# A change to a kernel

A Trainium2 kernel in raw Bass. Each change is traced through the code before it is run; then its result is given, and at the end why.

## The inputs

From the reference program:

~~~python
D_MODEL = 1024
BATCH = 1
SEQ = 1024
DEPTH = 1
N_META = 16
HEAD_DIM = 64
ATTN_HEADS = 8
ATTN_WIDTH = ATTN_HEADS * HEAD_DIM
CONV_WIDTH = D_MODEL - ATTN_WIDTH
CONV_GROUPS = CONV_WIDTH // HEAD_DIM
CONV_K = 3
BLOCK_Q = 128
N_EXPERT_GROUPS = 4
EXPERTS_PER_GROUP = 8
N_EXPERTS = N_EXPERT_GROUPS * EXPERTS_PER_GROUP
TOP_K = 2
D_EXPERT = 512
EXPERT_BLOCK = 128
EPS = 1e-6
MASK_VALUE = -1e30
SPLIT_SIZES = (ATTN_WIDTH, ATTN_WIDTH, ATTN_WIDTH, ATTN_HEADS, CONV_WIDTH, CONV_WIDTH, CONV_WIDTH)
PROJ_COLS = sum(SPLIT_SIZES)
SPLIT_POINTS = tuple(int(p) for p in np.cumsum(SPLIT_SIZES)[:-1])
kernel_name = "hymba_fox_shortconv_hiermoe_block"
_drawn_inputs = setup_inputs
def setup_inputs(seed: int = 0) -> dict:
    key = jax.random.key(seed)
    ks = jax.random.split(key, 20)
    def nrm(k, shape, scale):
        return jax.random.normal(k, shape, jnp.float32) * scale
    return {
        "x": nrm(ks[0], (BATCH, SEQ, D_MODEL), 1.0),
        "meta_tokens": nrm(ks[1], (N_META, D_MODEL), 1.0),
        "norm_mix_g": 1.0 + nrm(ks[2], (DEPTH, D_MODEL), 0.02),
        "w_in": nrm(ks[3], (DEPTH, D_MODEL, PROJ_COLS), D_MODEL ** -0.5),
        "b_forget": jax.random.uniform(ks[4], (DEPTH, ATTN_HEADS), jnp.float32, 1.0, 5.0),
        "q_norm_g": 1.0 + nrm(ks[5], (DEPTH, HEAD_DIM), 0.02),
        "k_norm_g": 1.0 + nrm(ks[6], (DEPTH, HEAD_DIM), 0.02),
        "conv_w": nrm(ks[7], (DEPTH, CONV_K, CONV_WIDTH), CONV_K ** -0.5),
        "attn_out_g": 1.0 + nrm(ks[8], (DEPTH, ATTN_WIDTH), 0.02),
        "conv_out_g": 1.0 + nrm(ks[9], (DEPTH, CONV_WIDTH), 0.02),
        "w_out": nrm(ks[10], (DEPTH, D_MODEL, D_MODEL), D_MODEL ** -0.5),
        "norm_ffn_g": 1.0 + nrm(ks[11], (DEPTH, D_MODEL), 0.02),
        "w_router_group": nrm(ks[12], (DEPTH, D_MODEL, N_EXPERT_GROUPS), D_MODEL ** -0.5),
        "b_router_group": nrm(ks[13], (DEPTH, N_EXPERT_GROUPS), 0.01),
        "w_router_expert": nrm(ks[14], (DEPTH, D_MODEL, N_EXPERTS), D_MODEL ** -0.5),
        "b_router_expert": nrm(ks[15], (DEPTH, N_EXPERTS), 0.01),
        "w_gate": nrm(ks[16], (DEPTH, N_EXPERTS, D_MODEL, D_EXPERT), D_MODEL ** -0.5),
        "w_up": nrm(ks[17], (DEPTH, N_EXPERTS, D_MODEL, D_EXPERT), D_MODEL ** -0.5),
        "w_down": nrm(ks[18], (DEPTH, N_EXPERTS, D_EXPERT, D_MODEL), D_EXPERT ** -0.5),
    }
def setup_inputs(seed=0):
    import zlib
    import numpy as np
    out = dict(_drawn_inputs(seed))
    spreads = {}
    factors = {'q_norm_g': 3.452,
     'k_norm_g': 3.147,
     'attn_out_g': 3.227,
     'conv_out_g': 3.105,
     'norm_ffn_g': 2.898,
     'b_router_group': 6.689,
     'b_router_expert': 5.342}
    for name, (base, spread) in spreads.items():
        noise = np.random.default_rng([zlib.crc32(name.encode()), seed]).standard_normal(out[name].shape)
        drawn = base * np.exp(spread * noise) if base else spread * noise
        out[name] = __import__('jax').numpy.asarray(drawn.astype(out[name].dtype))
    for name, factor in factors.items():
        out[name] = (out[name] * factor).astype(out[name].dtype)
    return out
~~~

## The kernel

This version passes the check below. Parts that the changes do not touch are left out, as marked.

~~~python
import concourse.bass as bass
from concourse import mybir
from contextlib import ExitStack
F32 = mybir.dt.float32
BF16 = mybir.dt.bfloat16
I32 = mybir.dt.int32
U32 = mybir.dt.uint32
F32R = mybir.dt.float32r
ALU = mybir.AluOpType
ACT = mybir.ActivationFunctionType
AX = mybir.AxisListType
P = 128
D = 1024
KT = D // P
T = 1024
NT = T // P
META = 16
KEYS = T + META
H = 8
HD = 64
AW = H * HD
CW = D - AW
CT = CW // P
PAIRS = H // 2
UNITS = PAIRS * T // P
BIG = 3e38
NG = 4
NE = 32
EG = NE // NG
F = 512
FT = F // P
EPS = 1e-6
NEG = -1e30
MAX_OVER = 2 * T // P - 1
COLS = NE + MAX_OVER + 11
LAST = NE + MAX_OVER + 3
HALF = 64
FIXED = 2
NOWHERE = 1 << 20
WC = 8 + NE
STEPS = T // P
TABC = STEPS * NE
TABW = TABC + 8
DEAL, RUN = 16, P // 16
VC = AW // 2
CT_AT, V_FIRST = 3, 5
HH = H // 2
COL_V = 2 * AW
COL_B = 3 * AW + H
COL_C, COL_H = COL_B + CW, COL_B + 2 * CW
BASE = 16512
class Plan:
    def __init__(self, nc, at, end):
        self.nc, self.at, self.end = nc, at, end
    def __call__(self, name, shape, dt=F32):
        n = 1
        for s in shape[1:]:
            n *= s
        size = n * (2 if dt == BF16 else 4)
        t = self.nc.alloc_sbuf_tensor_at(name, list(shape), dt, offset=self.at)
        self.at += -(-size // 32) * 32
        assert self.at <= self.end, (name, self.at, self.end)
        return t
def first_step(r):
    return PAIRS * r + PAIRS + 2
PE_EXTRA = {(0, "a"): "N", (0, "d"): "M", (1, "c"): "W0", (1, "d"): "W1", (2, "c"): "U0", (2, "d"): "U1",
            (3, "c"): "L", (3, "d"): "LT", (5, "b"): "G"}
META_STEP = UNITS - PAIRS - 2
DVE_EXTRA = {(-1, "d"): "SQ", (0, "a"): "O", (0, "b"): "N", (1, "a"): "A", (1, "b"): "AL", (1, "d"): "W0",
             (2, "a"): "W1", (2, "b"): "U2", (2, "d"): "U0", (3, "a"): "U1", (3, "d"): "L", (4, "a"): "LT",
             (4, "d"): "RT", (5, "c"): "G", (6, "c"): "GT"}
FOLLOWS = {"G": "S"}
ACT_EXTRA = {(0, "b"): "ASQ", (1, "a"): "ARS", (1, "b"): "AH", (2, "a"): "URS", (2, "d"): "U0", (5, "d"): "GE"}
def extras_at(table, step, place):
    return [(kind, r) for r in reversed(range(NT)) for (rel, at), kind in table.items()
            if at == place and step == first_step(r) + rel and step < UNITS + 2]
R7, R6 = NT - 1, NT - 2
PE_TAIL = [("N", R7), ("M", R7), ("W0", R7), ("G", R6), ("W1", R7), ("FIRST", R6), ("U0", R7), ("U1", R7), ("L", R7),
           ("LT", R7), ("G", R7), ("CNT", 0), ("FIRST", R7), ("KIND", 0)]
DVE_TAIL = [("O", R7), ("N", R7), ("LT", R6), ("A", R7), ("AL", R7), ("RT", R6), ("GL", 0), ("W0", R7),
# ... lines 81 to 86 stand in the diff
XJOBS.insert(XJOBS.index(("N", META_STEP // PAIRS - 1)) + 1, ("MS", NT - 1))
TAIL_FROM = len(XJOBS)
XJOBS += PE_TAIL + [("PLACE", 0)]
XTURN = {job: n for n, job in enumerate(XJOBS)}
def x_bank(job):
    if job == ("G", R6):
        return 2
    n = XTURN[job] - TAIL_FROM - (XTURN[job] > XTURN[("G", R6)])
    return 5 if n >= 0 and n % 2 == 0 else 7
def x_before(job):
    return max([n + 1 for n in range(XTURN[job]) if x_bank(XJOBS[n]) == x_bank(job)], default=0)
def ring_jobs():
    jobs = [("T", NT)] + [("T", t) for t in range(NT)]
    for c in range(CT):
        jobs += [("C", c), ("H", c), ("B", c)]
        if c:
            jobs.append(("R", c - 1))
    toks = [NT] + list(range(NT))
    jobs += [("V", NT, 1), ("V", 0, 1), ("R", CT - 1)] + [("V", t, 1) for t in range(1, NT)]
    jobs += [("Z", t, part) for part in range(2) for t in range(NT)]
    jobs.append(("CUM", 0))
    keys = [("K", t, part) for part in range(2) for t in toks]
    jobs += keys[:CT_AT + 1] + [("CT", 0)] + keys[CT_AT + 1:]
    values = [("V", t, 0) for t in toks]
    jobs += [("Q", t, 0) for t in range(NT)] + values[:V_FIRST]
    jobs += [("Q", t, 1) for t in range(NT)] + values[V_FIRST:]
    return jobs
JOBS = ring_jobs()
TURN = {job: n for n, job in enumerate(JOBS)}
def side(job):
    return TURN[job] % 2
def uses(job):
    return TURN[job] // 2 + 1
def width(i):
    return META + P * (i + 1)
def first_key(i):
    return META if width(i) > 1024 else 0
def turns(u):
    blocks = [(a, j) for a in range(2) for j in range(u // PAIRS + 2)]
    out = []
    while blocks:
        n = 4 if len(out) % 2 else 3
        out.append(blocks[:n])
        blocks = blocks[n:]
    return out
def turns_before(u, odd):
    return sum(len(turns(v)[odd::2]) for v in range(u))
def build(nc, x, meta, g_mix, w_in, b_forget, gq, gk, conv_w, g_attn, g_conv, w_out, g_ffn,
          w_rg, b_rg, w_re, b_re, w_gate, w_up, w_down, out):
    ctx = ExitStack()
    with ctx:
        def sem(name):
            return ctx.enter_context(nc.semaphore(name))
        top = BASE + 212864
        small = Plan(nc, BASE, BASE + 24000)
        ident = small("ident", [P, P])
        maskf = small("maskf", [P, P])
        tri = small("tri", [P, P])
        tris = small("tris", [P, P])
        ones = small("ones", [P, P])
        blockones = small("blockones", [P, P])
        iota128 = small("iota128", [P, P])
        ones64 = small("ones64", [P, P], F32R)
        sel = small("sel", [H, CT, P])
        l2 = small("l2", [P, H])
        l2T = small("l2T", [H, P])
        wr = small("wr", [P, KT, WC])
        gattnT = small("gattnT", [P, CT])
        gconvT = small("gconvT", [P, CT])
        convwT = small("convwT", [P, 3, CT])
        bf_b = small("bf_b", [P, H])
        gqk_b = small("gqk_b", [P, 2, HD])
        br_b = small("br_b", [P, WC])
        stat = small("stat", [P, 2, H])
        ms = small("ms", [P, 4])
        negmax = small("negmax", [P, 2, 2])
        rowsum = small("rowsum", [P, 2, H])
        iotag = small("iotag", [P, NE])
        lgt = small("lgt", [P, WC])
        top8 = small("top8", [P, 2, 8])
# ... lines 167 to 170 left out
        both = small("both", [P, NT, NE])
# ... lines 172 to 223 left out
        conv_parts = [[c_(f"w_{n}_{s}", [P, KT, 3 * P], F32R) for n in ("high", "low")] for s in range(2)]
# ... lines 225 to 253 left out
        z_parts = [[Plan(nc, qT_at + 4 * KT * 3 * P * (2 * s + m), kn_at)(f"wz_{n}_{s}", [P, CT, D // 2], F32R)
# ... lines 255 to 339 left out
        ps = ctx.enter_context(nc.psum_tensor("ps", [P, 8, 512], F32))
        OB = 6
        big = ps[:, :, :].rearrange("p b n -> p (b n)")
        def buf(job, width, rows=P):
# ... lines 344 to 365 left out
        zx_in = [[sem(f"zx_in_{part}_{n}") for n in range(2)] for part in range(2)]
        z_out = [[sem(f"z_out_{part}_{n}") for n in range(2)] for part in range(2)]
# ... lines 368 to 399 left out
        pt_made = sem("pt_made")
# ... lines 401 to 439 left out
        done_with = {m: [sem(f"done_with_{m}_{s}") for s in range(2)] for m in "gud"}
# ... lines 441 to 506 left out
        def _(sp):
# ... lines 508 to 600 left out
        def _(pool):
# ... lines 602 to 671 left out
            for n in (1, 0):
# ... lines 673 to 679 left out
                for h in range(H // 2):
                    own = half_ck[:, h, META:].rearrange("p (t k) -> p t k", k=P)
                    nc.gpsimd.tensor_tensor(own, own, maskf[:, :].unsqueeze(1).broadcast_to([P, NT, P]),
# ... lines 683 to 795 left out
        def _(pe):
            mm = nc.tensor.matmul
# ... lines 798 to 811 left out
            def three(o, lhs, rhs, k, last=KT - 1):
                (a_high, a_low), (b_high, b_low) = lhs, rhs
                mm(o, a_high, b_high, start=(k == 0), stop=False)
                mm(o, a_high, b_low, start=False, stop=False)
                return mm(o, a_low, b_high, start=False, stop=(k == last))
# ... lines 817 to 832 left out
            def conv_mean(c):
# ... lines 834 to 836 left out
                for j in range(2):
                    last = mm(ps[:, 3 * side(job) + j, :], blockones[:, :], ysq[:, 512 * j:512 * (j + 1)],
# ... lines 839 to 851 left out
            def turn_cum():
                job = ("CT", 0)
                start(job)
                wait_used(pe, ("CUM", 0))
                b0 = 3 * side(job)
                for t in range(NT):
                    nc.tensor.transpose(ps[0:H, b0 + t // 4, P * (t % 4):P * (t % 4 + 1)], cum[:, t, :], ident[:, :])
                done(job, nc.tensor.transpose(ps[0:H, b0 + 2, 0:META], cum[0:META, NT, :], ident[0:META, 0:META]))
            def turn_heads(n):
                kind, t, part = qk[n]
                if n >= 2:
                    pe.wait_ge(heads_out, n - 1)
                pe.wait_ge(kn_ready, n + 1)
                r = rows(t)
                for m in range(HH // 2):
                    last = nc.tensor.transpose(turned_heads(n)[:, P * m:P * m + r],
                                               kn[0:r, n % 2, 2 * m:2 * m + 2, :].rearrange("p h d -> p (h d)"),
                                               ident[0:r, 0:r])
                last.then_inc(heads_turned, 1)
            def scores(u):
                i, c = divmod(u, PAIRS)
                if u:
                    pe.wait_ge(scores_taken, 2 * u)
                for b in range(first_key(i), width(i), 512):
                    n = min(width(i) - b, 512)
                    for a in range(2):
                        o = 1024 * a + b - first_key(i)
                        half_rows = slice(HD * a, HD * (a + 1))
                        last = mm(big[:, o:o + n], qT[half_rows, c, P * i:P * (i + 1)],
                                  kT[half_rows, c, b:b + n], start=True, stop=True)
                        if b + n == width(i):
                            last.then_inc(scores_made, 1)
            def turn(u, g):
                blocks = turns(u)[g]
                pe.wait_ge(probs_ready, 2 * u + 1 + blocks[-1][0])
                earlier = turns_before(u, g % 2) + g // 2
                if earlier:
                    pe.wait_ge(pt_out[g % 2], earlier)
                for m, (a, j) in enumerate(blocks):
                    at = max(0, META + P * (j - 1))
                    last = nc.tensor.transpose(turn_buf(g, len(blocks))[:, P * m:P * (m + 1)],
                                               probs[:, u % 2, a, at:at + P], ident[:, :])
                last.then_inc(pt_made, 1)
            def times_v(u, part, parts):
                i, c = divmod(u, PAIRS)
                if part == 0:
                    if c == 0 and i:
                        pe.wait_ge(o_taken, i)
                    for odd in range(2):
                        pe.wait_ge(pt_out[odd], turns_before(u + 1, odd))
                n = i + 2
                for j in range(n * part // parts, n * (part + 1) // parts):
                    r, t = (META, NT) if j == 0 else (P, j - 1)
                    for a in range(2):
                        h = 2 * c + a
                        m = a * n + j
                        last = mm(ps[HD * a:HD * (a + 1), OB, P * c:P * (c + 1)], v[0:r, t, HD * h:HD * (h + 1)],
                                  pT[u % 2][0:r, P * m:P * (m + 1)], start=(j == 0), stop=(j == n - 1))
                if part == parts - 1:
                    last.then_inc(pv_done, 1)
            def extra(kind, i):
                job = (kind, i)
                if x_before(job):
                    pe.wait_ge(x_used, x_before(job))
                b0 = x_bank(job)
                if kind == "N":
                    pe.wait_ge(l2_ready, i + 1)
                    last = nc.tensor.transpose(ps[0:H, b0, 0:P], l2[:, :], ident[:, :])
                elif kind == "M":
                    wait_x_used(pe, ("N", i))
                    for c in range(CT):
                        mm(ps[:, b0, P * c:P * (c + 1)], sel[:, c, :], l2T[:, :], start=(c == 0), stop=False)
                    pe.wait_ge(asq_ready, i + 1)
                    last = mm(ps[:, b0, :], blockones[:, :], asq[:, :], start=False, stop=True)
                elif kind in ("W0", "W1"):
                    j = int(kind[1])
                    pe.wait_ge(aTl_ready, i + 1)
                    if i == 0:
                        pe.wait_ge(wol_ready, CT)
                    for k in range(CT):
                        last = three(ps[:, b0, :], [a[:, k, :] for a in (aTh, aTl)],
                                     [w[:, k, 512 * j:512 * (j + 1)] for w in (woh, wol)], k, CT - 1)
                elif kind in ("U0", "U1"):
                    if kind == "U0" and i == R7:
                        pe.wait_ge(u2_first_half, 1)
                    else:
                        pe.wait_ge(u2_ready, i + 1)
                    for m in range(KT // 2):
                        k = KT // 2 * int(kind[1]) + m
                        last = nc.tensor.transpose(ps[:, b0, P * m:P * (m + 1)], u2[:, P * k:P * (k + 1)],
                                                   ident[:, :])
                elif kind == "L":
                    wait_x_used(pe, ("U1", i))
                    for k in range(KT):
                        last = mm(ps[0:WC, b0, 0:P], wr[:, k, :], u2T[:, k, :], start=(k == 0), stop=(k == KT - 1))
                elif kind == "LT":
                    wait_x_used(pe, ("L", i))
                    last = nc.tensor.transpose(ps[:, b0, 0:WC], lgc[:, :], ident[0:WC, 0:WC])
                elif kind == "MS":
                    for a in range(2):
                        if a:
                            pe.wait_ge(first_meta, 1)
                        half_rows = slice(HD * a, HD * (a + 1))
                        for c in range(PAIRS):
                            last = mm(ps[:, b0, META * (2 * c + a):META * (2 * c + a + 1)],
                                      qT[half_rows, c, P * i:P * (i + 1)], kT[half_rows, c, 0:META],
                                      start=True, stop=True)
                        if a == 0:
                            last.then_inc(first_meta, 1)
                elif kind == "G":
                    pe.wait_ge(both_ready, i + 1)
                    mm(ps[:, b0, 0:NE], tris[:, :], both[:, i, :], start=True, stop=False)
                    last = mm(ps[:, b0, 0:NE], ones[:, :], prev[:, i, :], start=False, stop=True)
                elif kind == "FIRST":
                    pe.wait_ge(routing_operands, i - R6 + 1)
                    for k in range(2):
                        last = mm(ps[:, b0, 0:FIXED], rank_hot[:, k, :], first_code[:, k, :],
                                  start=(k == 0), stop=(k == 1))
                elif kind == "CNT":
                    last = mm(ps[0:NE, b0, 0:1], prev[:, NT, :], ones[:, 0:1], start=True, stop=True)
                elif kind == "KIND":
                    pe.wait_ge(routing_operands, 3)
                    mm(ps[0:NE, b0, 0:3], tris[0:NE, 0:NE], kinds[:, :], start=True, stop=True)
                    last = mm(ps[0:NE, b0, 3:6], ones[0:NE, 0:NE], kinds[:, :], start=True, stop=True)
                else:
                    pe.wait_ge(routing_operands, 4)
                    for n in range(STEPS):
                        last = mm(ps[0:1, b0, 0:COLS], codes[:, n:n + 1], placehot[:, n, :],
                                  start=(n == 0), stop=(n == STEPS - 1))
                last.then_inc(x_made, 1)
            def stream(bank, n):
# ... lines 983 to 988 stand in the diff
            for t in toks[-2:]:
                wait_used(pe, ("T", t))
            for c in range(CT):
                channels("C", c)
                channels("H", c)
                channels("B", c)
                if c == 1:
                    pe.wait_ge(consts, 2)
                if c:
                    conv_mean(c - 1)
            for n, t in enumerate(toks):
                tokens(("V", t, 1), CT)
                if n == 1:
                    conv_mean(CT - 1)
            pe.wait_ge(conv_l_ready, CT)
            for part in range(2):
                for t in range(NT):
                    job = ("Z", t, part)
                    start(job)
                    for k in range(CT):
                        if t == 0 and k % (CT // 2) == 0:
                            pe.wait_ge(chunk_low, 2 * (Z0 + part) + k // (CT // 2) + 1)
                        last = three(ps[:, 3 * side(job), :],
                                     [c_[:, k, P * t:P * (t + 1)] for c_ in (conv_h, conv_l)],
                                     [w[:, k, :] for w in chunk_parts[Z0 + part]], k, CT - 1)
                    done(job, last)
            job = ("CUM", 0)
            start(job)
            pe.wait_ge(lf_ready, 1)
            mm(ps[:, 3 * side(job), 0:(NT + 1) * H], tri[:, :], lf[:, :, :].rearrange("p t h -> p (t h)"),
               start=True, stop=False)
            done(job, mm(ps[:, 3 * side(job), 0:(NT + 1) * H], ones[:, :],
                         facc[:, :, :].rearrange("p t h -> p (t h)"), start=False, stop=True))
            for n, job in enumerate(qk):
                tokens(job, head_chunk[job[0], job[2]])
                if n and n != last_q0 + 1:
                    turn_heads(n - 1)
                if n == CT_AT:
                    turn_cum()
                if n in (last_q0, len(qk) - 1):
                    ts = toks[:V_FIRST] if n == last_q0 else toks[V_FIRST:]
                    tokens(("V", ts[0], 0), VB)
                    turn_heads(n)
                    for t in ts[1:]:
                        tokens(("V", t, 0), VB)
            pe.wait_ge(heads_out, len(qk))
            for t in toks[-2:]:
                wait_used(pe, ("V", t, 0))
            for u in range(UNITS + 2):
                if u < UNITS:
                    scores(u)
                if u < first_step(0):
                    stream(7, 3)
                for kind, i in extras_at(PE_EXTRA, u, "a"):
                    extra(kind, i)
                n = len(turns(u - 1)) if 1 <= u <= UNITS else 0
                for g in range(min(2, n)):
                    turn(u - 1, g)
                if u >= 2:
                    times_v(u - 2, 0, 2)
                for kind, i in extras_at(PE_EXTRA, u, "b"):
                    extra(kind, i)
                if u == META_STEP:
                    extra("MS", NT - 1)
# ... lines 1053 to 1058 stand in the diff
                for g in range(4, n):
                    turn(u - 1, g)
                for kind, i in extras_at(PE_EXTRA, u, "d"):
                    extra(kind, i)
            for kind, i in PE_TAIL:
                stream(3, STREAMED.get((kind, i), 0))
                extra(kind, i)
            stream(3, 6)
            def turn_tokens(b, s):
                pe.wait_ge(xg_in[s], 16 * ((b - s) // 2 + 1))
                pe.wait_ge(x_taken, b + 1)
                for k in range(KT):
                    last = nc.tensor.transpose(big[:, P * k:P * (k + 1)], xg[:, s, k::KT], ident[:, :])
                last.then_inc(x_turned, 1)
            def product(m, b, nth, s, ks=range(KT)):
                o = ps[:, {"g": (2, 7)[s], "u": 3}[m], :]
                if ks[0] == 0:
                    pe.wait_ge(x_taken, b + 2)
                for k in ks:
                    if k % (KT // 2) == 0:
                        pe.wait_ge(w_low[m], 2 * nth + k // (KT // 2) + 1)
                    mm(o, xh[s][:, k, :], wh[m][:, k, :], start=(k == 0), stop=False)
                    mm(o, xh[s][:, k, :], wl[m][:, s, k, :], start=False, stop=False)
                    last = mm(o, xl[s][:, k, :], wh[m][:, k, :], start=False, stop=(k == KT - 1))
                if ks[-1] == KT - 1:
                    last.then_inc(done_with[m][s], 1)
            def product_half(b, ks):
                if ks[0] == 0:
                    pe.wait_ge(x_taken, b + 2)
                    for m in "gu":
                        pe.wait_ge(w_in_sems[m][1], 8 * (b + 1))
                for k in ks:
                    for n, m in enumerate("gu"):
                        last = mm(ps[HALF * n:HALF * (n + 1), 7, :], xa[:, k, :], raw[m][:, 1, k, :],
                                  start=(k == 0), stop=(k == KT - 1))
                        if k == KT - 1:
                            last.then_inc(done_with[m][1], 1)
            def turn_hidden(b):
                pe.wait_ge(hid_ready, b + 1)
                pe.wait_ge(h_taken, b + 1)
                for k in range(FT):
                    last = nc.tensor.transpose(ps[:, 4, P * k:P * (k + 1)], hid[:, k::FT], ident[:, :])
                last.then_inc(hid_turned, 1)
            def down(b, nth, s):
                pe.wait_ge(h_taken, b + 2)
                pe.wait_ge(y_taken, b + 1)
                for n in range(2):
                    pe.wait_ge(w_low["d"], 2 * nth + n + 1)
                    for k in range(FT // 2 * n, FT // 2 * (n + 1)):
                        for j in range(2):
                            o, r = ps[:, 5 + j, :], 2 * k + j
                            mm(o, hh[:, k, :], wh["d"][:, r, :], start=(k == 0), stop=False)
                            mm(o, hh[:, k, :], wl["d"][:, s, r, :], start=False, stop=False)
                            last = mm(o, hl[:, k, :], wh["d"][:, r, :], start=False, stop=(k == FT - 1))
                last.then_inc(done_with["d"][s], 1)
            def down_half(b):
                pe.wait_ge(h_taken, b + 2)
                pe.wait_ge(y_taken, b + 1)
                pe.wait_ge(w_in_sems["d"][1], 8 * (b + 1))
                for k in range(FT):
                    for j in range(2):
                        last = mm(ps[HALF * j:HALF * (j + 1), 5 + j, :], ha[:, k, :], wd[:, 1, k, 512 * j:512 * (j + 1)],
                                  start=(k == 0), stop=(k == FT - 1))
                last.then_inc(done_with["d"][1], 1)
            low_ks, high_ks = range(KT // 2), range(KT // 2, KT)
            turn_tokens(0, 0)
            product("g", 0, 0, 0, low_ks)
            extra("PLACE", 0)
            product("g", 0, 0, 0, high_ks)
            turn_tokens(1, 1)
            product("u", 0, 0, 0)
            wait_x_used(pe, ("PLACE", 0))
            pe.wait_ge(route_ready, 1)
            pairs_from = pe.value_load(plan[0:1, 0:1], min_val=2, max_val=LAST)
            half_from = pe.value_load(plan[0:1, 1:2], min_val=1, max_val=LAST // 2)
            last = pe.value_load(plan[0:1, 2:3], min_val=4, max_val=LAST)
            with pe.Fori(0, pairs_from, 2) as b:
                product("g", b + 1, b + 1, 1, low_ks)
                turn_hidden(b)
                product("g", b + 1, b + 1, 1, high_ks)
# ... lines 1139 to 1165 left out
        def _(act):
# ... lines 1167 to 1215 left out
            A(ones64[:, :], blockones[:, :], ACT.Copy).then_inc(exact_ready, 1)
# ... lines 1217 to 1226 left out
            for c in range(CT):
# ... lines 1228 to 1231 left out
                b0 = 3 * side(job)
                A(csb[:, :].rearrange("p (j n) -> p j n", j=3), ps[:, b0:b0 + 3, 0:(T + 2) // 3],
# ... lines 1234 to 1240 left out
            for n, t in enumerate(toks):
                job, r = ("V", t, 1), rows(t)
                wait_made(act, job)
                b0 = 3 * side(job)
                A(v[0:r, t, VC:], ps[0:r, b0, 0:AW - VC], ACT.Copy)
                A(fz[0:r, t, :], ps[0:r, b0, AW - VC:AW - VC + H], ACT.Copy).then_inc(used[side(job)], 1)
# ... lines 1247 to 1273 left out
            for n, job in enumerate(qk):
# ... lines 1275 to 1283 left out
                if n == CT_AT:
# ... lines 1285 to 1289 left out
                    b0 = 3 * side(job)
                    A(ckT[:, META:].rearrange("p (b n) -> p b n", b=2), ps[0:H, b0:b0 + 2, :], ACT.Copy,
                      scale=-1.0).then_inc(ck_turned, 1)
                    A(ckT[:, 0:META], ps[0:H, b0 + 2, 0:META], ACT.Copy, scale=-1.0).then_inc(ck_turned, 1)
# ... lines 1294 to 1471 left out
        def _(dve):
# ... lines 1473 to 1478 left out
            def bc(ap, shape):
                return ap.unsqueeze(2).broadcast_to(shape)
# ... lines 1481 to 1516 left out
            for c in range(CT):
# ... lines 1518 to 1520 left out
                b0 = 3 * side(job)
                V.tensor_tensor(uc[:, :].rearrange("p (j n) -> p j n", j=3), ps[:, b0:b0 + 3, 0:(T + 2) // 3],
# ... lines 1523 to 1541 left out
            then(V.tensor_tensor(fz[:, :, :], fz[:, :, :], bf_b[:, :].unsqueeze(1).broadcast_to([P, NT + 1, H]),
# ... lines 1543 to 1571 left out
            for n, job in enumerate(qk):
# ... lines 1573 to 1587 left out
                if kind == "Q":
                    V.tensor_tensor(dst, dst, gqk_b[:, 0, :].unsqueeze(1).broadcast_to([P, HH, HD]),
# ... lines 1590 to 1594 left out
            def extra(kind, i):
# ... lines 1596 to 1626 left out
                elif kind == "U2":
                    dve.wait_ge(u2rs_ready, i + 1)
                    if i:
                        dve.wait_ge(rows_out, 32 * i)
                        wait_x_made(dve, ("U1", i - 1))
# ... lines 1632 to 1639 left out
                elif kind == "U0":
                    dve.wait_ge(u2T_first, i + 1)
                    dve.sem_inc(x_used, 1)
                elif kind == "U1":
# ... lines 1644 to 1691 left out
                elif kind == "G":
                    job = ("G", i)
                    wait_x_made(dve, job)
                    V.tensor_tensor(rk2[:, :, :], one[:, :, :],
                                    ps[:, x_bank(job), 0:NE].unsqueeze(1).broadcast_to([P, 2, NE]),
# ... lines 1697 to 1726 left out
                elif kind == "S":
                    then(V.tensor_tensor(over7[:, :, :], bc(rank[:, :], [P, 2, 7]),
                                         lim[:, :].unsqueeze(1).broadcast_to([P, 2, 7]), ALU.is_ge))
# ... lines 1730 to 1865 left out
            V.tensor_tensor(placehot[:, :, :], bc(place_p[:, :], [NE, STEPS, COLS]),
                            iota128[0:NE, 0:COLS].unsqueeze(1).broadcast_to([NE, STEPS, COLS]),
# ... lines 1868 to 1961 left out
~~~

## The check

Each version is built for the chip and then run in the instruction-level simulator with its race detector on. The run must end, and the outputs must be finite and agree with the reference within bounds. A version can fail by a data race, a semaphore race, a deadlock, NaN or inf, wrong values, a read of memory that it has not written, or a refusal by the build. The simulator fills memory that was never written with NaN and refuses most reads of bytes that still belong to an earlier tile.

## Change 1, to the kernel above

~~~diff
--- before.py
+++ after.py
@@ -81,6 +81,7 @@
             ("G", R6), ("W1", R7), ("HOT", R6), ("U2", R7), ("FIRST", R6), ("S", R6), ("GT", R6), ("U0", R7), ("U1", R7), ("GL", 1),
             ("L", R7), ("LT", R7), ("RT", R7)]
 ACT_TAIL = [("ASQ", R7), ("ARS", R7), ("AH", R7), ("GH", 0), ("GE", R6), ("URS", R7), ("U0", R7)]
+BEFORE_TURNS = {("U0", 0): 10, ("U0", 1): 6}
 STREAMED = { ("W0", R7): 13, ("FIRST", R6): 8, ("U0", R7): 3, ("L", R7): 3, ("LT", R7): 2, ("G", R7): 10,
             ("FIRST", R7): 3, ("KIND", 0): 6}
 XJOBS = [job for u in range(UNITS + 2) for place in "abcd" for job in extras_at(PE_EXTRA, u, place)]
@@ -983,6 +984,10 @@
                 for _ in range(n):
                     mm(ps[:, bank, :], ones64[:, :], ones64[:, :].unsqueeze(1).broadcast_to([P, 4, P]),
                        start=True, stop=True)
+            def stream_beside_scores(n):
+                for _ in range(n):
+                    mm(ps[:, 1, P:], ones64[:, :], ones64[:, :].unsqueeze(1).broadcast_to([P, 3, P]),
+                       start=True, stop=True)
             pe.wait_ge(consts, 1)
             for n, t in enumerate(toks):
                 turn_x(t, n)
@@ -1053,6 +1058,7 @@
                 for g in range(2, min(4, n)):
                     turn(u - 1, g)
                 for kind, i in extras_at(PE_EXTRA, u, "c"):
+                    stream_beside_scores(BEFORE_TURNS.get((kind, i), 0))
                     extra(kind, i)
                 if u >= 2:
                     times_v(u - 2, 1, 2)
~~~

### Trace

1. The hunks:
 - Hunk 1 adds the table `BEFORE_TURNS = {("U0", 0): 10, ("U0", 1): 6}`. It leaves `XJOBS`, `XTURN` and every semaphore count alone.
 - Hunk 2 adds `stream_beside_scores(n)`: n matmuls of `ones64` by `ones64` broadcast to [128, 3, 128], into `ps[:, 1, P:]`. That is PSUM bank 1, columns 128 to 511, with no wait and no increment.
 - Hunk 3 calls it in place "c", before each `extra(kind, i)`.

2. Operands. The output is 128 partitions by 384 fp32, inside one 2 KiB bank. The moving operand gives 3 * 128 = 384 columns. `ones64` is [P, P] F32R, is written on the scalar queue by `A(ones64[:, :], blockones[:, :], ACT.Copy)`, and already feeds `stream`. The existing form differs only in four repeats against 512 columns. `.get(..., 0)` yields zero for other jobs. This closes as legal.

3. When does it run? `first_step(r)` is 4r + 6, and `(2, "c")` is U0. Row 0 gives step 8 with ten matmuls. Row 1 gives step 12 with six. Row 2 at step 16 has no entry, and neither do later rows up to row 6. Row 7 would be step 36, beyond `UNITS + 2`, and the tail loop uses `STREAMED` only.

4. Which banks do the scores hold? `o = 1024 * a + b - first_key(i)` puts a=0 in banks 0 and 1, and a=1 in banks 2 and 3. At u=8, i=2 and width = 16 + 384 = 400, so bank 0 holds a=0 and bank 1 holds nothing. At u=12, i=3 and width = 16 + 512 = 528. The loop takes b=0, n=512, then b=512, n=16, so a=0 also writes bank 1, columns 0 to 15. At i=4 the width is 656 and bank 1 would hold columns 0 to 143; no stream is issued there.

5. Step 8: can an older reader still be in bank 1? Units 0 to 8 put no scores there. Earlier ring jobs may have used banks 0 to 2, but the loop is entered after `pe.wait_ge(heads_out, len(qk))` and the waits on the last V jobs, and `scores(u)` then waits for earlier units. No conflict shows in the printed lines for ten matmuls at step 8.

6. Step 12: are any bytes overwritten? Columns 0 to 15 and 128 to 511 are disjoint. `start=True` clears the written bits over the whole bank, but each score matmul is a complete start-and-stop group, so no open sum is lost. Values by themselves stay right.

7. Step 12: is the bank free of other engines? The order on the tensor queue is `scores(12)`, `turn(11, 0)`, `turn(11, 1)`, `times_v(10, 0, 2)`, `turn(11, 2)`, the six streamed matmuls, then `extra("U0", 1)`. `scores(12)` increments `scores_made` for a=0 after its bank 1 piece, which releases the consumer of a 528-wide row reaching into bank 1. That consumer is not the tensor engine, which cannot read PSUM, so it is the vector or scalar engine. Its lines are left out, but columns 512 to 527 of the row must be read before `scores_taken` allows reuse.

8. Does any wait before the stream cover that read? `scores(12)` waited for `scores_taken >= 24`, which covers units 0 to 11 only. Unit 11 has eight blocks, grouped 3, 4, 1; its last turn waits for `probs_ready >= 2 * 11 + 1 + 1 = 24`, again unit 11. The `pt_out` waits concern transposed probabilities of unit 11 and earlier. `times_v(10, ...)` waits on turns of unit 10. Nothing asks for a 25th or 26th take of scores. The first wait on `scores_taken` that does is in `scores(13)`, `scores_taken >= 26`, after the stream.

9. Do disjoint columns suffice? The Trainium skill's PSUM page states that TensorE writes and a ScalarE or VectorE access in one bank and 32-partition quadrant collide at disjoint columns too, with an error and wrong reads. Both accesses span all 128 partitions, so every quadrant is shared. The stream at step 12 follows the release of unit 11's probabilities, just when unit 12's scores are being consumed.

10. Remaining places. No semaphore count moves, so no deadlock or semaphore race is added. SBUF does not grow. `scores(13)` rewrites columns 0 to 15 later on the same in-order queue.

11. Forecast: the ten matmuls of step 8 are harmless, while the six of step 12 write bank 1 with no order against the consumer of unit 12's a=0 scores. A PSUM bank conflict is expected to be reported first. The residual doubt is whether the detector would accept disjoint columns or find the accesses apart in time.

Verdict before the run: it fails with a data race (chance of passing: 19 in 100).

### Result

The version failed with a data race.

~~~text
PsumBankConflict: PSUM bank conflict (core 0): PE WRITE(ps) and the earlier DVE READ(ps) both use PSUM bank 1, partitions 0-31, and nothing orders them: the earlier instruction is DVE instruction #291 and engine PE is only synchronized with DVE instructions through #290.
Prior Instruction I-8132 : DVE TENSOR_TENSOR_REDUCE_ADD_MIN wait:S[pt_made]>=25 out=[dt.float32@probs_159_set:[[4160, 128], [1, 528]], dt.float32@negmax_69_set:[[4, 128], [1, 1]]] in=[dt.float32@ps_set:[[4096, 128], [1, 528]], dt.float32@ck_low_107_set:[[4160, 128], [1, 528]], 300000000000000000000000000000000000000, -1] isa_opcode=174 verify=True op_name=TENSOR_TENSOR_REDUCE_ADD_MIN rd1_en=True subdim=0 shape=CustomDveShape.TTSS imm2=0.0 row=1 perf_max=0 stateful=False 
Current Instruction I-4060 :  PE Matmult out=[dt.float32@ps_set+640:[[4096, 128], [1, 384]]] in=[dt.float32r@ones64_56_set:[[128, 128], [0, 3], [1, 128]], dt.float32r@ones64_56_set:[[128, 128], [1, 128]]] start_tensor_calc=True stop_tensor_calc=True tile_size=(128, 128) tile_position=(0, 0) 
~~~

## Trying a fix

Steps 7 to 9 found this fault. The 384-column PE write at offset 640 is the stream at step 12; the 528-wide DVE read, after `pt_made` 25 (turns through unit 10), takes unit 12's a=0 scores. The stream needs a bank already handed back: bank 7, after the job's own `x_used` wait.

~~~diff
--- before.py
+++ after.py
@@ -987,5 +987,5 @@
             def stream_beside_scores(n):
                 for _ in range(n):
-                    mm(ps[:, 1, P:], ones64[:, :], ones64[:, :].unsqueeze(1).broadcast_to([P, 3, P]),
+                    mm(ps[:, 7, P:], ones64[:, :], ones64[:, :].unsqueeze(1).broadcast_to([P, 3, P]),
                        start=True, stop=True)
             pe.wait_ge(consts, 1)
@@ -1059,4 +1059,6 @@
                     turn(u - 1, g)
                 for kind, i in extras_at(PE_EXTRA, u, "c"):
+                    if (kind, i) in BEFORE_TURNS:
+                        pe.wait_ge(x_used, x_before((kind, i)))
                     stream_beside_scores(BEFORE_TURNS.get((kind, i), 0))
                     extra(kind, i)
~~~

Both U0 jobs have `x_bank` 7, and `extra` already waits for the same `x_used` count before writing that bank. With the wait moved ahead of the stream, earlier readers of bank 7 are done, and the U0 transposes overwrite all 512 columns in queue order before `x_made` rises. The repeated wait adds no count and no new dependence, so a deadlock is unlikely. The small doubt is a left-out use of bank 7. Chance of passing: 93 in 100.

The patched version passed the check.

The run confirms the repair in the simulator; the patched version was not run on a chip. The patch cures the fault: the filler leaves bank 1 and follows bank 7's earlier users. It keeps ten and six matmuls, but gives up overlap with the wait for `x_used`. Step 8's stream was moved as well, though no run reported a conflict there. The two hunks were tested together, so neither is proven alone. Most of the lines that raise `x_used` are left out, so that its count covers every earlier reader of bank 7 rests on the existing wait in `extra` and on the run.

## Why change 1 failed

The deciding rule, from the Trainium skill's PSUM page and the message, is that two engines' accesses to one bank and quadrant must be ordered; disjoint columns do not help. Before the change only `scores` wrote bank 1 in this loop's printed lines, and its wait for `scores_taken` covered all earlier units' takes.

A chip would be exposed too: if the accesses overlap in time, the skill page gives `PSUM_COLLISION` and mostly wrong reads (not run).

The trace in hindsight. The forecast was right. Step 8 decided it, by showing that no PE wait before the stream at step 12 reaches unit 12's takes, with step 9 supplying the bank rule. Step 7 left the reader open between vector and scalar because its lines are left out; the message names DVE. The doubt in step 11 about disjoint columns is settled: they were refused. Step 5's claim that step 8 is harmless fits the 400-wide rows and the report, which concerns a 528-wide read; the patched version does not test it, since it moves that stream as well.

To carry over. When filler matmuls are placed in unused columns of a PSUM bank, find every access by another engine to that bank in the same quadrants, on each loop trip that runs the filler, and check that a wait orders the two, since accesses to disjoint columns in one bank and quadrant can still collide.
